# A change to a kernel

A Trainium2 kernel in raw Bass. Each change is traced through the code before it is run; then its result is given, and at the end why.

## The inputs

From the reference program:

~~~python
D_MODEL = 1024
BATCH = 1
SEQ = 1024
DEPTH = 2
N_META = 16
GRID_W = 64
N_MIXERS = 3
RMS_EPS = 1e-6
NA_HEADS = 16
NA_HEAD_DIM = D_MODEL // NA_HEADS
WIN_H = 8
WIN_W = 16
COL_QBLOCK = WIN_W
COL_KBLOCK = 2 * WIN_W
GQA_Q_HEADS = 16
GQA_KV_HEADS = 4
GQA_HEAD_DIM = D_MODEL // GQA_Q_HEADS
Q_BLOCK = 128
ROPE_THETA = 10000.0
ML_HEADS = 4
ML_QK_DIM = D_MODEL // (2 * ML_HEADS)
ML_V_DIM = D_MODEL // ML_HEADS
ML_CHUNK = 64
FFN_RAW = -(-8 * D_MODEL // 3)
FFN_HIDDEN = -(-FFN_RAW // 256) * 256
kernel_name = 'hybrid_natten_gqa_mlstm_encoder'
_drawn_inputs = setup_inputs
def setup_inputs(seed: int = 0) -> dict:
    key = jax.random.key(seed)
    ks = jax.random.split(key, 24)
    f32 = jnp.float32
    n_a = len(range(0, DEPTH, N_MIXERS))
    n_b = len(range(1, DEPTH, N_MIXERS))
    n_c = len(range(2, DEPTH, N_MIXERS))
    def w(k, shape, fan_in):
        return jax.random.normal(k, shape, f32) * (fan_in ** -0.5)
    def gain(k, shape):
        return 1.0 + 0.05 * jax.random.normal(k, shape, f32)
    gqa_cols = (GQA_Q_HEADS + 2 * GQA_KV_HEADS) * GQA_HEAD_DIM
    ml_cols = 2 * ML_HEADS * ML_QK_DIM + 2 * ML_HEADS * ML_V_DIM + 4 * ML_HEADS
    ib = 0.1 * jax.random.normal(ks[15], (n_c, 2, ML_HEADS), f32)
    fb = jnp.linspace(3.0, 6.0, ML_HEADS, dtype=f32) + 0.1 * jax.random.normal(ks[16], (n_c, 2, ML_HEADS), f32)
    c_gate_bias = jnp.stack([ib[:, 0], fb[:, 0], ib[:, 1], fb[:, 1]], axis=1)
    return {
        'x': jax.random.normal(ks[0], (BATCH, SEQ, D_MODEL), f32),
        'meta_tokens': jax.random.normal(ks[1], (N_META, D_MODEL), f32),
        'norm_mix': gain(ks[2], (DEPTH, D_MODEL)),
        'norm_ffn': gain(ks[3], (DEPTH, D_MODEL)),
        'norm_final': gain(ks[4], (D_MODEL,)),
        'a_w_qkv': w(ks[5], (n_a, D_MODEL, 3 * D_MODEL), D_MODEL),
        'a_rel_bias': 0.5 * jax.random.normal(ks[6], (n_a, NA_HEADS, 2 * WIN_H - 1, 2 * WIN_W - 1), f32),
        'a_meta_bias': 0.1 * jax.random.normal(ks[7], (n_a, NA_HEADS, N_META), f32),
        'a_w_o': w(ks[8], (n_a, D_MODEL, D_MODEL), D_MODEL),
        'b_w_qkv': w(ks[9], (n_b, D_MODEL, gqa_cols), D_MODEL),
        'b_q_norm': gain(ks[10], (n_b, GQA_HEAD_DIM)),
        'b_k_norm': gain(ks[11], (n_b, GQA_HEAD_DIM)),
        'b_w_o': w(ks[12], (n_b, D_MODEL, D_MODEL), D_MODEL),
        'c_w_in': w(ks[13], (n_c, D_MODEL, ml_cols), D_MODEL),
        'c_gate_bias': c_gate_bias,
        'c_out_norm': gain(ks[14], (n_c, ML_HEADS * ML_V_DIM)),
        'c_w_o': w(ks[17], (n_c, ML_HEADS * ML_V_DIM, D_MODEL), ML_HEADS * ML_V_DIM),
        'ffn_w1': w(ks[18], (DEPTH, D_MODEL, FFN_HIDDEN), D_MODEL),
        'ffn_w3': w(ks[19], (DEPTH, D_MODEL, FFN_HIDDEN), D_MODEL),
        'ffn_w2': w(ks[20], (DEPTH, FFN_HIDDEN, D_MODEL), FFN_HIDDEN),
    }
def setup_inputs(seed=0):
    import zlib
    import numpy as np
    out = dict(_drawn_inputs(seed))
    spreads = {}
    factors = {'norm_mix': 3.271, 'a_meta_bias': 8.0, 'b_q_norm': 8.0, 'b_k_norm': 8.0}
    for name, (base, spread) in spreads.items():
        noise = np.random.default_rng([zlib.crc32(name.encode()), seed]).standard_normal(out[name].shape)
        drawn = base * np.exp(spread * noise) if base else spread * noise
        out[name] = __import__('jax').numpy.asarray(drawn.astype(out[name].dtype))
    for name, factor in factors.items():
        out[name] = (out[name] * factor).astype(out[name].dtype)
    return out
~~~

## The kernel

This version passes the check below. Parts that the changes do not touch are left out, as marked.

~~~python
from contextlib import ExitStack
import numpy as np
import concourse.bass as bass
from concourse import mybir
from concourse.alu_op_type import AluOpType as ALU
F32 = mybir.dt.float32
F32R = mybir.dt.float32r
BF16 = mybir.dt.bfloat16
ACT = mybir.ActivationFunctionType
AX = mybir.AxisListType
P = 128
D = 1024
KC = D // P
GRID = 1024
META = 16
T = GRID + META
NB = 3
CW = 348
TP = NB * CW
BANKS = [(NB, CW), (2, 512)]
TOK = [TP, GRID]
TW = 9 * P
# ... lines 23 to 27 left out
WC = 32
# ... lines 29 to 31 left out
SN = (WR + 1) * WC
KN = (ROWS + 2) * COLS
HD = 64
# ... lines 35 to 39 left out
FIT = HID // (2 * P)
EPS = 1e-6
NEG = 1e30
# ... lines 43 to 63 stand in the diff
def gqa_order():
    order = []
    for g in range(NG + 1):
        new, old = g < NG, g > 0
# ... lines 68 to 74 left out
def build(nc, A, C, out):
    es = ExitStack()
    with es:
        def sem(name):
            return es.enter_context(nc.semaphore(name))
        def sb(name, shape, dt, stack=None):
# ... lines 81 to 87 stand in the diff
        OB = (5, 3)
        uh = sb("uh", [P, KC, TP], F32R)
# ... lines 90 to 96 left out
        ones = sb("ones", [P, P], F32)
# ... lines 98 to 104 left out
                at = sb("at", [P, 2, TP], F32, st)
# ... lines 106 to 136 left out
        with ExitStack() as st:
# ... lines 138 to 143 left out
            tq = sb("tq", [P, 2, 3, TP], F32, st)
            tn = sb("tn", [P, 2, 3, TP], F32, st)
            nwt = sb("nwt", [P, 2, TP], F32, st)
        with ExitStack() as st:
            ident_r = sb("ident_r", [P, P], F32R, st)
            tqb = sb("tqb", [P, 2, TP], F32, st)
            tkv = sb("tkv", [P, TW], F32, st)
            uhf = uh[:, :, :].rearrange("p k t -> p (k t)")
            ulf = ul[:, :, :].rearrange("p k t -> p (k t)")
            qh = [sb("qh0", [P, QW], F32R, st)[:, :], uhf[:, 0:QW]]
# ... lines 154 to 163 stand in the diff
        s_raw = [sem("raw_slot0_loaded"), sem("raw_slot1_loaded")]
        s_rawk = [sem("raw_slot0_k_loaded"), sem("raw_slot1_k_loaded")]
# ... lines 166 to 180 left out
        s_qsp = [sem(f"qkv_chunk{c}_spilled") for c in range(3)]
        s_qld = sem("qkv_loaded")
        s_vt = sem("gqa_v_transposed")
# ... lines 184 to 193 left out
        s_osp = sem("o_spilled")
# ... lines 195 to 202 left out
        U_NA, U_WO, U_FF, U_GQ = 0, [48, 264], [64, 280], 240
# ... lines 204 to 243 left out
        s_gmem = sem("gqa_float_memory_cleared")
# ... lines 245 to 249 left out
        s_vgh = sem("gqa_v_by_key")
        s_rot = sem("qk_rotated")
        s_gqh = sem("gqa_hi_made")
        s_gql = sem("gqa_lo_made")
        s_mx = sem("max_scores_done")
        s_mr = sem("max_taken")
        s_mrow = sem("max_row_spread")
        s_mset = sem("max_row_set")
        s_sc = sem("gqa_scores_done")
        s_gex = sem("gqa_exp_done")
        s_gpv = sem("gqa_pv_done")
        s_gob = sem("gqa_o_made")
        s_gc2 = sem("k_gain_loaded")
        s_gs1 = sem("gqa_hi_parts")
        s_cs = sem("cosine_part_made")
# ... lines 265 to 270 stand in the diff
            def fetch(n, slot, src):
                if not (isinstance(n, int) and n < 2):
                    sp.wait_ge(s_wrd, n - 1)
                if len(src.shape) == 4:
                    dst = wraw[:, slot, :].rearrange("p (k s c) -> p k s c", s=2, c=HD)
                    sp.dma_start(dst[:, :, 0, :], src[:, :, 0, :]).then_inc(s_rawk[slot], 16)
                    sp.dma_start(dst[:, :, 1, :], src[:, :, 1, :]).then_inc(s_raw[slot], 16)
                    return
                dst = wraw[:, slot, 0:src.shape[1] * P].rearrange("p (k c) -> p k c", c=P)
                sp.dma_start(dst, src).then_inc(s_raw[slot], 16)
            def fetch_chunk(n, w, c0):
                for j in range(2):
                    fetch(n + j, j, w[:, 4 * j:4 * j + 4, bass.ds(c0, P)])
# ... lines 284 to 287 left out
            def fetch_down(n, l, it):
                for m in range(KC):
                    fetch(n + m, m % 2, w_2[l][:, bass.ds(2 * it, 2), P * m:P * m + P])
# ... lines 291 to 316 left out
            for m in range(KC):
                sp.dma_start(h_spill[:, m, :], h[:, m, :]).then_inc(s_hsp, 16)
            fetch_chunk(2, w_qkv, D)
            fetch_chunk(4, w_qkv, 0)
            sp.wait_ge(s_brow, 16 * CB)
            load_bias(0, 0)
            load_bias(0, 1)
            with sp.Fori(0, NPAIR - 1) as p:
                fetch_chunk(6 * p + 6, w_qkv, P * p + (P + 2 * D))
                fetch_chunk(6 * p + 8, w_qkv, P * p + (P + D))
                sp.wait_ge(s_bm, 34 * p + 17)
                load_bias(p + 1, 0)
                fetch_chunk(6 * p + 10, w_qkv, P * p + P)
                sp.wait_ge(s_bm, 34 * p + 34)
# ... lines 331 to 333 left out
            with sp.Fori(0, NG) as g:
                for c in range(2):
                    fetch_chunk(6 * g + (U_GQ + 2 * c), w_qkv_b, 2 * P * g + P * c)
                for j in range(2):
# ... lines 338 to 346 stand in the diff
                sp.wait_ge(s_fca, i + 1)
                sp.wait_ge(s_fcb, i + 1)
                sp.dma_start(out_g[i % 2, :, CB * (i // 2):CB * (i // 2) + CB, :],
                             fin[:, i % 2, :]).then_inc(s_out[i % 2], 16)
            for stored in s_out:
                sp.wait_ge(stored, 16 * 4)
        @block.gpsimd
        def _(po):
            def split(n, slot, loads, w=512):
                po.wait_ge(s_raw[slot], 16 * loads)
                if not (isinstance(n, int) and n < 2):
                    po.wait_ge(s_un, n - 1)
                nc.gpsimd.tensor_tensor(wh[:, slot, 0:w], wraw[:, slot, 0:w],
                                        ones[:, 0:1].to_broadcast([P, w]), ALU.mult).then_inc(s_whi, 1)
                po.wait_ge(s_whi, n + 1)
                nc.gpsimd.tensor_tensor(wl[:, slot, 0:w], wraw[:, slot, 0:w],
                                        wh[:, slot, 0:w].bitcast(F32), ALU.subtract).then_inc(s_wrd, 1)
            def split_pair(n, half, w=512, kv=None):
# ... lines 365 to 369 left out
            def split_ffn(l):
                n0 = U_FF[l]
# ... lines 372 to 433 left out
            def attend_pair(p, more):
# ... lines 435 to 446 left out
                if more:
                    po.wait_ge(s_bm, 34 * p + 34)
                    split(6 * p + 11, 1, 3 * p + 6)
                    pair_meta_bias(p + 1)
            po.wait_ge(s_mbn, 2)
# ... lines 452 to 454 left out
            with po.Fori(0, NPAIR - 1) as p:
# ... lines 456 to 460 left out
            with po.Fori(0, NG - 1) as g:
                split_pair(6 * g + (U_GQ + 2), 3 * g + (U_GQ // 2 + 1))
                split_pair(6 * g + (U_GQ + 4), 3 * g + (U_GQ // 2 + 2), kv=g)
                split_pair(6 * g + (U_GQ + 6), 3 * g + (U_GQ // 2 + 3))
            split_pair(6 * NG + (U_GQ - 4), 3 * NG + (U_GQ // 2 - 2))
# ... lines 466 to 479 stand in the diff
        def _(pe):
            def unit(n, slot, set_, xh, xl, ks_, first, last, l=0):
                nb, cw = BANKS[l]
                pe.wait_ge(s_wrd, n + 1)
                for i, k in enumerate(ks_):
                    a, b = wh[:, slot, P * i:P * i + P], wl[:, slot, P * i:P * i + P]
                    for ti, (w, x) in enumerate(((a, xh), (a, xl), (b, xh))):
                        for c in range(nb):
                            mm = nc.tensor.matmul(
                                PS[:, set_ + c, 0:cw], w, x[k][:, c * cw:(c + 1) * cw],
                                start=(first and i == 0 and ti == 0),
                                stop=(last and i == len(ks_) - 1 and ti == 2))
                mm.then_inc(s_un, 1)
            def dense(n, set_, xh, xl, need, l=0):
                pe.wait_ge(s_df, need)
                for j in range(2):
                    unit(n + j, j, set_, xh, xl, range(4 * j, 4 * j + 4), j == 0, j == 1, l)
            uhc, ulc = [uh[:, k, :] for k in range(KC)], [ul[:, k, :] for k in range(KC)]
            def spread(set_, w, x, l=0):
                nb, cw = BANKS[l]
                for c in range(nb):
                    mm = nc.tensor.matmul(PS[:, set_ + c, 0:cw], w, x[:, c * cw:(c + 1) * cw],
# ... lines 502 to 540 left out
            for i in range(9):
                n = P if i < 8 else META
                pe.wait_ge(s_xl[i], 16)
                for f in range(2):
                    if i:
                        pe.wait_ge(s_xrb if f else s_xra, i)
                    for c in range(4):
                        k = 4 * f + c
                        mm = nc.tensor.transpose(PS[:, 6 + f, c * n:(c + 1) * n],
# ... lines 550 to 569 left out
            def attend_pair(p, more):
                g = 3 * p + G_NA
                dense(6 * p + 4, D0, uhc, ulc, g + 2)
                def scores(u):
                    hd, v = u // 9, u % 9
                    pe.wait_ge(s_sb, TILES * p + max(u - 1, 0))
                    for i, k in enumerate((k3[hd], l3[hd])):
                        if v < 8:
                            j, x = v // 2, v % 2
                            mm = nc.tensor.matmul(PS[:, 6 + u % 2, 0:SN], qs[:, hd, P * v:P * v + P],
                                                  k[:, 5 * x:5 * x + WR + 1, K0[j]:K0[j] + WC],
                                                  start=(i == 0), stop=(i == 1))
                        else:
                            mm = nc.tensor.matmul(PS[:, 6 + u % 2, 0:WC], qs[:, hd, GRID:GRID + P],
                                                  k[:, 0, 0:WC], start=(i == 0), stop=(i == 1))
                    mm.then_inc(s_s, 1)
                def fill(f, tiles):
                    pe.wait_ge(s_tl, FILLS * p + max(f - 1, 0))
                    for c, t in enumerate(tiles):
                        mm = nc.tensor.transpose(PS[:, 3 + f % 2, P * c:P * c + P], t, ident[:, :])
                    mm.then_inc(s_tf, 1)
                def probs(u):
                    v = u % 9
                    pe.wait_ge(s_pr, TILES * p + (u + 1))
                    if v == 8:
                        at_ = [0]
                    elif v % 2:
                        at_ = [384, 0, 128, 256]
                    else:
                        at_ = [WC, WC + 128, WC + 256, 0]
                    fill(6 + u, [pb[:, u % 3, a:a + P] for a in at_])
                def pv(i):
# ... lines 602 to 606 left out
                    if v == 4:
                        for i2, t in enumerate((pmh, pml)):
                            mm = nc.tensor.matmul(PS[:, 5, 0:P], vst[:, 16, hd, :], t[:, :],
# ... lines 610 to 614 left out
                    for i2, t in enumerate((pth, ptl)):
                        parts = [(4 * v + 1, 1, 0, 256), (4 * v + 2, 2, 0, 256), (4 * v, 0, 0, 128),
                                 (4 * v + 3, 3, 128, 256), (16 + v % 2, 3, 0, 128), (16 + v % 2, 0, 128, 256)]
                        for i3, (tile, idx, a, b) in enumerate(parts):
                            mm = nc.tensor.matmul(PS[:, 5, o0 + a:o0 + b], vst[:, tile, hd, :],
# ... lines 620 to 654 left out
            for n, (what, g, c) in enumerate(order):
                set_ = D1 if n % 2 else D0
                if what == "w":
                    dense(6 * g + U_GQ + 2 * c, set_, uhc, ulc, G_GQ + n - 1)
# ... lines 659 to 661 left out
                if what == "sum":
                    pe.wait_ge(s_gsq, 3 * g + 3)
                    for i in range(3):
                        for b in range(NB):
                            mm = nc.tensor.matmul(PS[:, set_ + b, 0:CW], selb[:, i, :],
                                                  tn[:, g % 2, i, b * CW:(b + 1) * CW],
                                                  start=(i == 0), stop=(i == 2))
                    mm.then_inc(s_ga, 1)
                elif what == "spread":
                    pe.wait_ge(s_grc, g + 1)
                    spread(set_, bcb[:, c, :], ssq[:, :]).then_inc(s_ga, 1)
                else:
# ... lines 674 to 741 stand in the diff
            stat(4)
            for i in range(8):
                pe.wait_ge(s_fs, KC * (i // 4 + 1))
                for f in range(2):
                    if i:
                        pe.wait_ge(s_fcb if f else s_fca, i)
                    for c in range(4):
                        mm = nc.tensor.transpose(PS[:, 6 + f, P * c:P * c + P],
                                                 h[:, 4 * f + c, P * i:P * i + P], ident[:, :])
                    mm.then_inc(s_ft, 1)
        @block.scalar
        def _(act):
# ... lines 754 to 858 left out
            def attend_pair(p, more):
# ... lines 860 to 864 left out
                def exp(u):
                    w = SN if u % 9 < 8 else WC
                    act.wait_ge(s_sb, TILES * p + (u + 1))
                    nc.scalar.activation(pb[:, u % 3, 0:w], pb[:, u % 3, 0:w], ACT.Exp,
                                         bias=small[:, u % 3, 0:1], scale=-1.0,
                                         accum_out=small[:, u % 3, 1:2]).then_inc(s_ex, 1)
                def t_hi(u):
                    hd, v = u // 9, u % 9
                    act.wait_ge(s_tf, FILLS * p + (u + 7))
                    bank = 3 + u % 2
# ... lines 875 to 884 left out
                def o_part(i):
                    act.wait_ge(s_pv, 10 * p + (5 * (i // 3) + (2, 4, 5)[i % 3]))
                    act.wait_ge(s_ob, 6 * p + i)
                    n = 512 if i % 3 < 2 else META
                    nc.scalar.activation(otmp[:, 0:n], PS[64:128, 5, 0:n], ACT.Copy).then_inc(s_oa, 1)
# ... lines 890 to 917 left out
                act.dma_start(o_spill[:, bass.ds(p, 1), :].rearrange("p a t -> p (a t)"), ob[:, :]).then_inc(s_osp, 16)
# ... lines 919 to 921 left out
            with act.Fori(0, NPAIR - 1) as p:
# ... lines 923 to 932 left out
                act.dma_start(gnb[64 * e:64 * e + 64, 0:1], A["b_q_norm"].rearrange("a (d b) -> (a d) b", b=1)).then_inc(s_gc, 16)
            act.dma_start(gnb[0:64, 1:2], A["b_k_norm"].rearrange("a (d b) -> (a d) b", b=1)).then_inc(s_gc2, 16)
# ... lines 935 to 942 stand in the diff
                    act.wait_ge(s_df, G_GQ + n + 1)
                    nc.scalar.activation(tn[:, g % 2, c, :], tq[:, g % 2, c, :], ACT.Square).then_inc(s_gsq, 1)
                elif what == "sum":
                    act.wait_ge(s_df, G_GQ + n + 1)
                    nc.scalar.activation(nwt[:, 0, :], ssq[:, :], ACT.Sqrt).then_inc(s_gsr, 1)
# ... lines 948 to 965 stand in the diff
                    nc.scalar.activation(ks[par][0:64, 0:TP], tkv[0:64, 0:TP], ACT.Copy).then_inc(s_gqh, 1)
                elif n == 1:
                    nc.scalar.activation(kx[par][0:64, 0:T], tkv[0:64, 0:T], ACT.Copy).then_inc(s_gs1, 1)
                else:
                    hh, half = divmod(n - 2, 2)
                    c, e = divmod(hh, 2)
                    q = slice(64 * half, 64 * half + 64)
                    nc.scalar.activation(qh[par][q, GRID * hh:GRID * hh + GRID], tqb[64 * e:64 * e + 64, c, 0:GRID],
                                         ACT.Copy).then_inc(s_gs1 if half == 0 else s_gqh, 1)
# ... lines 975 to 1011 stand in the diff
                act.wait_ge(s_ft, 2 * i + 1)
                if i >= 2:
                    act.wait_ge(s_out[i % 2], 16 * (i // 2))
                nc.scalar.activation(fin[:, i % 2, 0:512], PS[:, 6, :], ACT.Copy).then_inc(s_fca, 1)
        @block.vector
        def _(dve):
            def add_square(k, m, buf):
# ... lines 1019 to 1022 left out
                else:
                    dve.wait_ge(s_acc, (KC - 1) * k + m)
                    ins = nc.vector.tensor_tensor(ssq[:, 0:t], ssq[:, 0:t], buf[:, m % 2, 0:t], ALU.add)
                ins.then_inc(s_ssq if m == KC - 1 else s_acc, 1)
                if k < 4:
                    dve.wait_ge(s_uh, KC * k + m + 1)
                    nc.vector.scalar_tensor_tensor(ul[:, m, 0:t], h[:, m, 0:t], gains[:, k, m:m + 1],
                                                   uh[:, m, 0:t].bitcast(F32), op0=ALU.mult,
                                                   op1=ALU.subtract).then_inc(s_ur, 1)
# ... lines 1032 to 1041 left out
            def rsqrt(k, buf):
                dve.wait_ge(s_st, k + 1)
                l = k // 3
                nb, cw = BANKS[l]
# ... lines 1046 to 1051 left out
            def add_to_h(m, set_, need_sem, need, l):
                nb, cw = BANKS[l]
# ... lines 1054 to 1056 left out
            def ffn(l):
# ... lines 1058 to 1079 left out
                k0 = 2 * FIT * l
# ... lines 1081 to 1138 left out
            def attend_pair(p, more):
# ... lines 1140 to 1165 left out
                def t_lo(u):
                    hd, v = u // 9, u % 9
                    bank = 3 + u % 2
# ... lines 1169 to 1220 left out
            for cls, at_ in ((0, 8), (1, 0)):
                nc.vector.tensor_scalar(mbn[:, :, cls, at_:at_ + META],
                                        mb_raw[:, :].rearrange("p (h m) -> p h m", m=META), -1.0, None,
                                        ALU.mult).then_inc(s_mbn, 1)
            take_k(0)
            k_lo(0)
            with dve.Fori(0, NPAIR - 1) as p:
# ... lines 1228 to 1234 left out
            nc.vector.tensor_scalar(gnb[:, 0:1], gnb[:, 0:1], HD ** -0.5, None, ALU.mult).then_inc(s_gnb, 1)
            dve.wait_ge(s_gnb, 1)
            for n, (what, g, c) in enumerate(order):
                set_ = D1 if n % 2 else D0
                aux = sum(w != "w" for w, _, _ in order[:n])
                q = slice(0, 64) if c == 2 else slice(0, P)
                raw, t = tq[q, g % 2, c, :], tn[q, g % 2, c, :]
# ... lines 1242 to 1248 stand in the diff
                dve.wait_ge(s_ga, aux + 1)
                if what == "sum":
                    nc.vector.tensor_scalar(banks(ssq[:, :]), PS[:, set_:set_ + NB, 0:CW], 1.0 / HD, EPS,
                                            ALU.mult, ALU.add).then_inc(s_df, 1)
                    dve.wait_ge(s_gsr, g + 1)
                    refine(ssq[:, :], nwt[:, 0, :], nwt[:, 1, :], 3 + g).then_inc(s_grc, 1)
                elif what == "spread":
                    gain = gnb[q, 1:2] if c == 2 else gnb[q, 0:1]
                    nc.vector.scalar_tensor_tensor(banks(t), banks(raw), gain, PS[q, set_:set_ + NB, 0:CW],
                                                   op0=ALU.mult, op1=ALU.mult).then_inc(s_df, 1)
                    dve.wait_ge(s_df, G_GQ + n + 1)
                    nc.vector.tensor_tensor(raw, t, cosb[q, :], ALU.mult).then_inc(s_cs, 1)
                else:
                    dve.wait_ge(s_cs, sum(w == "spread" for w, _, _ in order[:n]))
                    nc.vector.tensor_tensor(banks(t), PS[q, set_:set_ + NB, 0:CW], banks(sinb[q, :]),
# ... lines 1264 to 1270 stand in the diff
                clear += [qx[par][64:P, a:min(a + 2 * TP, QW)] for a in range(0, QW, 2 * TP)]
                for t in clear:
                    base = 0 if t.shape[0] == P or t.shape[1] < TP and t.shape[0] == 64 else 64
                    nc.vector.tensor_copy(t, zero[base:base + t.shape[0], 0:t.shape[1]]).then_inc(s_gz, 1)
            nc.vector.tensor_copy(ident_r[:, :], ident[:, :]).then_inc(s_gz, 1)
            dve.wait_ge(s_gz, CLEARS - 2)
# ... lines 1277 to 1329 stand in the diff
            for half in (slice(0, GRID // 2), slice(GRID // 2, GRID)):
                for m in range(KC):
                    nc.vector.scalar_tensor_tensor(h[:, m, half], h[:, m, half], gains[:, 4, m:m + 1],
                                                   rstd[:, half], op0=ALU.mult,
                                                   op1=ALU.mult).then_inc(s_fs, 1)
# ... lines 1335 to 1398 left out
~~~

## The check

Each version is built for the chip and then run in the instruction-level simulator with its race detector on. The run must end, and the outputs must be finite and agree with the reference within bounds. A version can fail by a data race, a semaphore race, a deadlock, NaN or inf, wrong values, a read of memory that it has not written, or a refusal by the build. The simulator fills memory that was never written with NaN and refuses most reads of bytes that still belong to an earlier tile.

## Change 1, to the kernel above

~~~diff
--- before.py
+++ after.py
@@ -43,21 +43,25 @@
 NG = 4
 GH = NH // NG
 QB = 512
-NQB = GH * GRID // QB
+NBP = GH * GRID // (2 * QB)
 KT = 9
-STEPS = NQB * KT
+STEPS = NBP * KT
 MT = GH * GRID // P
+BT = MT // NBP
 QW = GH * GRID
 CLEARS = 2 * (4 + -(-QW // (2 * TP))) + 1
 GQ_GROUPS = 10 * NG
-V_AT = [4, 5, 6]
-H_AT = range(10, 60, 5)
-L_AT = [17, 28, 39, 48, 58]
+V_AT = [1, 2, 3]
+H_AT = [3, 5, 7, 10, 12, 14, 16, 19, 21, 23]
+L_AT = [6, 13, 16, 22, 24]
+O_AT = [3, 4]
+SUM_AT = 2
+ROW_AT = [6, 8]
 OR = 5
-M_AT = [0, 2, 4, 6]
-ROW_AT = 8
 PB = 6
-LAG = 4
+LAG = 2
+PADD = 5
+DADD = 3
 ARR, EW = 23, 48
 def banks(ap, l=0):
     return ap.rearrange("p (b c) -> p b c", b=BANKS[l][0])
@@ -81,7 +85,7 @@
             return (stack or es).enter_context(nc.sbuf_tensor(name, shape, dt))
         h_spill = nc.dram_tensor("h_spill", (P, KC, TP), F32, kind="Internal").ap()
         o_spill = nc.dram_tensor("o_spill", (P, KC, TP), F32, kind="Internal").ap()
-        qkv_spill = nc.dram_tensor("qkv_spill", (NG + 1, P, 3, TP), F32, kind="Internal").ap()
+        qkv_spill = nc.dram_tensor("qkv_spill", (NG, P, 3, TP), F32, kind="Internal").ap()
         bias_rows = nc.dram_tensor("bias_rows", (NH, CB, ARR, EW), F32, kind="Internal").ap()
         PS = es.enter_context(nc.psum_tensor("PS", [P, 8, 512], F32))
         D0, D1 = 0, 3
@@ -154,10 +158,12 @@
             qx = [sb("qx0", [P, QW], F32R, st)[:, :], ulf[:, 0:QW]]
             ks = [sb("ks0", [P, TW], F32R, st)[:, :], uhf[:, QW:QW + TW]]
             kx = [sb("kx0", [P, TW], F32R, st)[:, :], uhf[:, QW + TW:QW + 2 * TW]]
-            vg = [sb("vg0", [P, KT, P], F32, st), sb("vg1", [P, KT, P], F32, st)]
-            pf = sb("pf", [P, PB, QB], F32, st)
-            nmx = sb("nmx", [P, 4], F32R, st)
-            rcp = sb("rcp", [64, QB], F32, st)
+            vg = [sb("vg0", [P, KT, HD], F32, st), sb("vg1", [P, KT, HD], F32, st)]
+            pf = sb("pf", [P, PB, 2, QB], F32, st)
+            accp = sb("accp", [P, 2, QB], F32, st)
+            accd = sb("accd", [P, 2, QB], F32, st)
+            nmx = sb("nmx", [P, BT], F32R, st)
+            rcp = sb("rcp", [P, QB], F32, st)
             ob2 = sb("ob2", [P, 2, TP], F32, st)
         s_id = sem("ident_loaded")
         s_const = sem("gains_loaded")
@@ -265,6 +271,9 @@
         s_gnb = sem("q_gain_scaled")
         s_sr = sem("silu_scaled")
         s_grcp = sem("gqa_sums_inverted")
+        s_pacc = sem("gqa_p_added_by_pool")
+        s_dacc = sem("gqa_p_added_by_dve")
+        s_sum = sem("gqa_sums_done")
         block = es.enter_context(nc.Block())
         @block.sync
         def _(sp):
@@ -338,9 +347,9 @@
                     fetch(6 * g + (U_GQ + 4 + j), j, w_kv[:, 4 * j:4 * j + 4, :, bass.ds(HD * g, HD)])
             for m in range(2):
                 fetch_chunk(U_WO[1] + 2 * m, w_o[1], P * m)
-            with sp.Fori(0, NG) as g:
-                sp.wait_ge(s_gob, NQB * g + NQB)
-                sp.dma_start(o_spill[:, bass.ds(2 * g, 2), :], ob2[:, :, :]).then_inc(s_osp, 16)
+            for g in range(NG):
+                sp.wait_ge(s_gob, 2 * NBP * (g + 1))
+                sp.dma_start(o_spill[:, 2 * g:2 * g + 2, :], ob2[:, :, :]).then_inc(s_osp, 16)
             fetch_wo(1, 2)
             fetch_ffn(1)
             for i in range(8):
@@ -466,14 +475,44 @@
             split_pair(6 * NG + (U_GQ - 2), 3 * NG + (U_GQ // 2 - 1), kv=NG - 1)
             split_pair(U_WO[1], U_WO[1] // 2)
             for spilled in s_qsp:
-                po.wait_ge(spilled, 16 * NG + 16)
-            for t in (tkv[:, :], ob2[:, :, :], vg[0][:, KT - 1, HD:P], vg[1][:, KT - 1, HD:P]):
+                po.wait_ge(spilled, 16 * NG)
+            for t in (tkv[:, :], ob2[:, :, :], vg[0][:, KT - 1, :], vg[1][:, KT - 1, :]):
                 nc.gpsimd.memset(t, 0.0).then_inc(s_gmem, 1)
-            for t in vg:
-                nc.gpsimd.memset(t[:, 0:KT - 1, HD:P], 1.0).then_inc(s_gmem, 1)
-            po.wait_ge(s_gmem, 6)
-            for t in vg:
-                nc.gpsimd.memset(t[0:META, KT - 1, HD:P], 1.0).then_inc(s_gmem, 1)
+            def p_sum(n, kt):
+                first = KT * n
+                po.wait_ge(s_gex, 2 * (first + kt + 1))
+                if kt == 1:
+                    if n:
+                        po.wait_ge(s_dacc, DADD * (n - 1) + 2)
+                    nc.gpsimd.tensor_tensor(accp[:, :, :], pf[:, first % PB, :, :], pf[:, (first + 1) % PB, :, :],
+                                            ALU.add).then_inc(s_pacc, 1)
+                    return
+                po.wait_ge(s_pacc, PADD * n + kt - 1)
+                nc.gpsimd.tensor_tensor(accp[:, :, :], accp[:, :, :], pf[:, (first + kt) % PB, :, :],
+                                        ALU.add).then_inc(s_pacc, 1)
+            def lo_part(g, part):
+                par = g % 2
+                po.wait_ge(s_gqh, 5 * g + (part + 1))
+                if part == 0:
+                    nc.gpsimd.tensor_tensor(ks[par][64:128, 0:TP], tkv[0:64, 0:TP],
+                                            ks[par][0:64, 0:TP].bitcast(F32), ALU.subtract).then_inc(s_gql, 1)
+                    return
+                hh = part - 1
+                c, e = divmod(hh, 2)
+                r = slice(64 * e, 64 * e + 64)
+                nc.gpsimd.tensor_tensor(qx[par][0:64, GRID * hh:GRID * hh + GRID], tqb[r, c, 0:GRID],
+                                        qh[par][r, GRID * hh:GRID * hh + GRID].bitcast(F32),
+                                        ALU.subtract).then_inc(s_gql, 1)
+            for g in range(NG):
+                for s in range(STEPS):
+                    bp, kt = divmod(s, KT)
+                    n = NBP * g + bp
+                    if 1 <= kt <= PADD:
+                        p_sum(n, kt)
+                    if s in L_AT and g + 1 < NG:
+                        po.wait_ge(s_pacc, PADD * n + min(kt, PADD))
+                        lo_part(g + 1, L_AT.index(s))
+                        po.wait_ge(s_gql, 5 * (g + 1) + L_AT.index(s) + 1)
             split_wo(1)
             split_ffn(1)
         @block.tensor
@@ -674,68 +713,106 @@
                     pe.wait_ge(s_df, G_GQ + order.index(("spread", g, c)) + 1)
                     spread(set_, rotb[:, :], x).then_inc(s_ga, 1)
             pe.wait_ge(s_gz, CLEARS)
-            def tile_max(g, par, b, i):
-                t = 4 * b + i
-                pe.wait_ge(s_mr, MT * g + t)
-                for c, k0 in enumerate((0, CW, T - CW)):
-                    mm = nc.tensor.matmul(PS[:, c, 0:CW], qh[par][:, P * t:P * t + P],
+            def tile_max(n, i, set_=0):
+                g, bp = divmod(n, NBP)
+                par = g % 2
+                c, half = divmod(bp, 2)
+                q0 = GRID * (2 * c + i // 4) + QB * half + P * (i % 4)
+                if n:
+                    pe.wait_ge(s_mr, BT * n + i)
+                elif i >= 2:
+                    pe.wait_ge(s_mr, i - 1)
+                for j, k0 in enumerate((0, CW, T - CW)):
+                    mm = nc.tensor.matmul(PS[:, set_ + j, 0:CW], qh[par][:, q0:q0 + P],
                                           ks[par][:, k0:k0 + CW], start=True, stop=True)
                 mm.then_inc(s_mx, 1)
-            def max_row(g, b):
-                pe.wait_ge(s_mr, MT * g + (4 * b + 4))
+            def max_row(n, e):
+                pe.wait_ge(s_mr, BT * n + 4 * (e + 1))
                 for i in range(4):
-                    mm = nc.tensor.matmul(PS[:, 4, P * i:P * i + P], nmx[:, i:i + 1].to_broadcast([P, P]),
+                    mm = nc.tensor.matmul(PS[:, 4, P * i:P * i + P],
+                                          nmx[:, 4 * e + i:4 * e + i + 1].to_broadcast([P, P]),
                                           ident_r[:, :], start=True, stop=True)
                 mm.then_inc(s_mrow, 1)
+            def p_sums(n):
+                pe.wait_ge(s_dacc, DADD * (n + 1))
+                pe.wait_ge(s_mset, 2 * min(n + 2, NBP * NG))
+                for e in range(2):
+                    nc.tensor.matmul(PS[64 * e:64 * e + 64, 4, :], ones[:, 0:HD], accd[:, e, :],
+                                     start=True, stop=True).then_inc(s_sum, 1)
             def v_by_key(g, f):
                 pe.wait_ge(s_qld, 48 * g + 48)
-                if f or not isinstance(g, int):
+                if g or f:
                     pe.wait_ge(s_vgh, 3 * g + f)
                 for i, t in enumerate(range(4 * f, min(4 * f + 4, KT))):
                     mm = nc.tensor.transpose(PS[:, 4, P * i:P * i + P], tkv[:, P * t:P * t + P], ident[:, :])
                 mm.then_inc(s_vt, 1)
-            def attend(g, par):
-                pe.wait_ge(s_vgh, 3 * g + 3)
-                for s in range(STEPS + LAG):
-                    b, kt = divmod(s, KT)
-                    if s < STEPS:
-                        pe.wait_ge(s_gex, STEPS * g + max(s - 1, 0))
-                        for i, (k, q) in enumerate(((ks[par], qh[par]), (kx[par], qx[par]))):
-                            if kt == 0 and i:
-                                pe.wait_ge(s_mset, NQB * g + (b + 1))
-                            mm = nc.tensor.matmul(PS[:, 6 + s % 2, :], k[:, P * kt:P * kt + P],
-                                                  q[:, QB * b:QB * b + QB], start=(i == 0), stop=(i == 1))
-                        mm.then_inc(s_sc, 1)
-                        if kt == 0 and b in V_AT:
-                            v_by_key(g + 1, V_AT.index(b))
-                        nb = (g, par, b + 1) if b < NQB - 1 else (g + 1, 1 - par, 0)
-                        if kt == 0 and b == NQB - 1:
-                            pe.wait_ge(s_gql, 5 * g + 10)
-                            pe.wait_ge(s_gqh, 5 * g + 10)
-                        if kt in M_AT:
-                            tile_max(*nb, M_AT.index(kt))
-                        if kt == ROW_AT:
-                            if b in V_AT:
-                                pe.wait_ge(s_vgh, 3 * g + (4 + V_AT.index(b)))
-                            max_row(nb[0], nb[2])
-                    if s >= LAG:
-                        b2, kt2 = divmod(s - LAG, KT)
-                        pe.wait_ge(s_gex, STEPS * g + (s - LAG + 1))
-                        if kt2 == 0:
-                            pe.wait_ge(s_gob, NQB * g + max(b2 - 1, 0))
-                        nc.tensor.matmul(PS[:, OB[b2 % 2], :], vg[par][:, kt2, :], pf[:, (s - LAG) % PB, :],
-                                         start=(kt2 == 0), stop=(kt2 == KT - 1)).then_inc(s_gpv, 1)
+            def scores(s, e):
+                n, kt = divmod(s, KT)
+                g, bp = divmod(n, NBP)
+                par = g % 2
+                c, half = divmod(bp, 2)
+                q0 = GRID * (2 * c + e) + QB * half
+                if s:
+                    pe.wait_ge(s_gex, 2 * s - 1 + e)
+                for i, (k, q) in enumerate(((ks[par], qh[par]), (kx[par], qx[par]))):
+                    if kt == 0 and i:
+                        pe.wait_ge(s_mset, 2 * n + e + 1)
+                    mm = nc.tensor.matmul(PS[:, 6 + e, :], k[:, P * kt:P * kt + P], q[:, q0:q0 + QB],
+                                          start=(i == 0), stop=(i == 1))
+                mm.then_inc(s_sc, 1)
+            def p_v(s):
+                n, kt = divmod(s, KT)
+                par = n // NBP % 2
+                pe.wait_ge(s_gex, 2 * s + 2)
+                if kt == 0 and n >= 2:
+                    pe.wait_ge(s_gob, 2 * (n - 1))
+                for e in range(2):
+                    nc.tensor.matmul(PS[64 * e:64 * e + 64, OB[n % 2], :], vg[par][:, kt, :],
+                                     pf[:, s % PB, e, :], start=(kt == 0), stop=(kt == KT - 1),
+                                     skip_group_check=True).then_inc(s_gpv, 1)
             for f in range(3):
                 v_by_key(0, f)
             pe.wait_ge(s_gql, 5)
             pe.wait_ge(s_gqh, 5)
-            for i in range(4):
-                tile_max(0, 0, 0, i)
             pe.wait_ge(s_vgh, 3)
-            max_row(0, 0)
-            with pe.Fori(0, NG // 2) as i:
-                for par in range(2):
-                    attend(2 * i + par, par)
+            for i in range(BT):
+                tile_max(0, i, 5 * (i % 2))
+                if i == 4:
+                    max_row(0, 0)
+            pe.wait_ge(s_mset, 1)
+            max_row(0, 1)
+            for s in range(NG * STEPS):
+                n, kt = divmod(s, KT)
+                g, bp = divmod(n, NBP)
+                last = n == NBP * NG - 1
+                if bp == 0 and kt == 0:
+                    pe.wait_ge(s_vgh, 3 * g + 3)
+                scores(s, 0)
+                if s >= LAG:
+                    p_v(s - LAG)
+                scores(s, 1)
+                if bp == NBP - 1 and kt == 0 and not last:
+                    pe.wait_ge(s_gql, 5 * g + 10)
+                    pe.wait_ge(s_gqh, 5 * g + 10)
+                if kt < BT and not last:
+                    tile_max(n + 1, kt)
+                if kt == SUM_AT and n:
+                    p_sums(n - 1)
+                if kt == ROW_AT[0] and not last:
+                    if n:
+                        pe.wait_ge(s_grcp, 2 * n)
+                    max_row(n + 1, 0)
+                if kt == ROW_AT[0] + 1 and bp in V_AT and g + 1 < NG:
+                    pe.wait_ge(s_mset, 2 * n + 3)
+                    v_by_key(g + 1, V_AT.index(bp))
+                if kt == ROW_AT[1] and not last:
+                    pe.wait_ge(s_mset, 2 * n + 3)
+                    if bp in V_AT and g + 1 < NG:
+                        pe.wait_ge(s_vgh, 3 * g + (4 + V_AT.index(bp)))
+                    max_row(n + 1, 1)
+            for s in range(NG * STEPS - LAG, NG * STEPS):
+                p_v(s)
+            p_sums(NBP * NG - 1)
             proj_out(1)
             stat(3)
             ffn(1)
@@ -935,8 +1012,6 @@
             def spill_chunk(g, c, n):
                 act.wait_ge(s_rot, n)
                 act.dma_start(qkv_spill[g, :, c, :], tq[:, g % 2, c, :]).then_inc(s_qsp[c], 16)
-                if g == 0:
-                    act.dma_start(qkv_spill[NG, :, c, :], tq[:, 0, c, :]).then_inc(s_qsp[c], 16)
             rots = [(g, c) for what, g, c in order if what == "rot"]
             for n, (what, g, c) in enumerate(order):
                 if what == "w":
@@ -948,18 +1023,20 @@
                 elif what == "rot":
                     spill_chunk(g, c, rots.index((g, c)) + 1)
             for spilled in s_qsp:
-                act.wait_ge(spilled, 16 * NG + 16)
-            act.wait_ge(s_gmem, 8)
+                act.wait_ge(spilled, 16 * NG)
+            act.wait_ge(s_gmem, 4)
             def load(g):
                 for c in range(2):
                     act.dma_start(tqb[:, c, :], qkv_spill[bass.ds(g, 1), :, c, :]
                                   .rearrange("a p t -> (a p) t")).then_inc(s_qld, 16)
                 act.dma_start(tkv[:, 0:TP], qkv_spill[bass.ds(g, 1), :, 2, :]
                               .rearrange("a p t -> (a p) t")).then_inc(s_qld, 16)
-            def set_max(g, par, b):
-                act.wait_ge(s_mrow, NQB * g + (b + 1))
-                nc.scalar.activation(qx[par][64:65, QB * b:QB * b + QB], PS[64:65, 4, :],
-                                     ACT.Copy).then_inc(s_mset, 1)
+            def set_max(n, e):
+                g, bp = divmod(n, NBP)
+                c, half = divmod(bp, 2)
+                q0 = GRID * (2 * c + e) + QB * half
+                act.wait_ge(s_mrow, 2 * n + e + 1)
+                nc.scalar.activation(qx[g % 2][64:65, q0:q0 + QB], PS[64:65, 4, :], ACT.Copy).then_inc(s_mset, 1)
             def hi_part(g, par, n):
                 if n == 0:
                     act.wait_ge(s_qld, 48 * g + 48)
@@ -975,37 +1052,47 @@
             def v_copy(g, par, f):
                 act.wait_ge(s_vt, 3 * g + f + 1)
                 n = min(4, KT - 4 * f)
-                nc.scalar.activation(vg[par][:, 4 * f:4 * f + n, 0:HD],
+                nc.scalar.activation(vg[par][:, 4 * f:4 * f + n, :],
                                      PS[:, 4, 0:P * n].rearrange("p (t d) -> p t d", t=n)[:, :, HD:P],
                                      ACT.Copy).then_inc(s_vgh, 1)
-            def attend(g, par):
-                act.wait_ge(s_gql, 5 * g + 5)
-                act.wait_ge(s_gqh, 5 * g + 5)
-                act.wait_ge(s_vt, 3 * g + 3)
-                load(g + 1)
-                for s in range(STEPS):
-                    b, kt = divmod(s, KT)
-                    act.wait_ge(s_sc, STEPS * g + (s + 1))
-                    act.wait_ge(s_gpv, STEPS * g + (s - PB + 1) if s >= PB else STEPS * g)
-                    q = slice(0, META) if kt == KT - 1 else slice(0, P)
-                    nc.scalar.activation(pf[q, s % PB, :], PS[q, 6 + s % 2, :], ACT.Exp).then_inc(s_gex, 1)
-                    if kt == ROW_AT:
-                        set_max(*((g, par, b + 1) if b < NQB - 1 else (g + 1, 1 - par, 0)))
-                    if s in H_AT:
-                        hi_part(g + 1, 1 - par, H_AT.index(s))
-                    if kt == 1 and b in V_AT:
-                        v_copy(g + 1, 1 - par, V_AT.index(b))
+            def exp(s, e):
+                kt = s % KT
+                act.wait_ge(s_sc, 2 * s + e + 1)
+                if s >= PB and e == 0:
+                    act.wait_ge(s_gpv, 2 * (s - PB + 1))
+                    n0, kt0 = divmod(s - PB, KT)
+                    if kt0 <= PADD:
+                        act.wait_ge(s_pacc, PADD * n0 + max(kt0, 1))
+                    else:
+                        act.wait_ge(s_dacc, DADD * n0 + (1 if kt0 < KT - 1 else DADD))
+                q = slice(0, META) if kt == KT - 1 else slice(0, P)
+                nc.scalar.activation(pf[q, s % PB, e, :], PS[q, 6 + e, :], ACT.Exp).then_inc(s_gex, 1)
             load(0)
             act.wait_ge(s_gz, CLEARS)
             for n in range(10):
                 hi_part(0, 0, n)
             for f in range(3):
                 v_copy(0, 0, f)
-            set_max(0, 0, 0)
-            with act.Fori(0, NG // 2) as i:
-                for par in range(2):
-                    attend(2 * i + par, par)
-            act.wait_ge(s_mset, NQB * NG + 1)
+            set_max(0, 0)
+            set_max(0, 1)
+            for s in range(NG * STEPS):
+                n, kt = divmod(s, KT)
+                g, bp = divmod(n, NBP)
+                at_ = s % STEPS
+                if at_ == 0 and g + 1 < NG:
+                    act.wait_ge(s_gql, 5 * g + 5)
+                    act.wait_ge(s_gqh, 5 * g + 5)
+                    act.wait_ge(s_vt, 3 * g + 3)
+                    load(g + 1)
+                exp(s, 0)
+                exp(s, 1)
+                if kt in ROW_AT and n < NBP * NG - 1:
+                    set_max(n + 1, ROW_AT.index(kt))
+                if g + 1 < NG:
+                    if at_ in H_AT:
+                        hi_part(g + 1, (g + 1) % 2, H_AT.index(at_))
+                    if kt == ROW_AT[0] + 1 and bp in V_AT:
+                        v_copy(g + 1, (g + 1) % 2, V_AT.index(bp))
             proj_out(1)
             ffn(1)
             for i in range(8):
@@ -1242,7 +1329,7 @@
                 if what == "w":
                     dve.wait_ge(s_un, 6 * g + (U_GQ + 2 * c + 2))
                     if g >= 2:
-                        dve.wait_ge(s_qsp[c], 16 * g)
+                        dve.wait_ge(s_qsp[c], 16 * (g - 1))
                     nc.vector.tensor_tensor(banks(tq[:, g % 2, c, :]), PS[:, set_:set_ + NB, 0:CW],
                                             banks(rstd[:, :]), ALU.mult).then_inc(s_df, 1)
                     continue
@@ -1264,7 +1351,7 @@
                                             ALU.mult).then_inc(s_df, 1)
                     dve.wait_ge(s_df, G_GQ + n + 1)
                     nc.vector.tensor_tensor(raw, raw, t, ALU.add).then_inc(s_rot, 1)
-            dve.wait_ge(s_gmem, 8)
+            dve.wait_ge(s_gmem, 4)
             zero = ob2[:, :, :].rearrange("p a t -> p (a t)")
             for par in range(2):
                 clear = [ks[par][:, TP:TW], kx[par][0:64, T:TW], kx[par][64:P, :]]
@@ -1277,53 +1364,68 @@
             for par in range(2):
                 nc.vector.tensor_scalar(kx[par][64:65, 0:T], zero[64:65, 0:T], 1.0, None,
                                         ALU.add).then_inc(s_gz, 1)
-            def take_max(g, b, i):
-                t = 4 * b + i
-                dve.wait_ge(s_mx, MT * g + (t + 1))
-                dve.wait_ge(s_mrow, NQB * g + b)
-                nc.vector.tensor_reduce(nmx[:, i:i + 1], PS[:, 0:3, 0:CW], AX.XY, ALU.max,
+            def take_max(n, i, set_=0):
+                dve.wait_ge(s_mx, BT * n + i + 1)
+                if n:
+                    dve.wait_ge(s_mrow, 2 * n)
+                nc.vector.tensor_reduce(nmx[:, i:i + 1], PS[:, set_:set_ + 3, 0:CW], AX.XY, ALU.max,
                                         negate=True).then_inc(s_mr, 1)
-            def lo_part(g, par, n):
-                dve.wait_ge(s_gqh, 5 * g + (n + 1))
-                if n == 0:
-                    nc.vector.tensor_tensor(ks[par][64:128, 0:TP], tkv[0:64, 0:TP],
-                                            ks[par][0:64, 0:TP].bitcast(F32), ALU.subtract).then_inc(s_gql, 1)
+            def lo_part(part):
+                dve.wait_ge(s_gqh, part + 1)
+                if part == 0:
+                    nc.vector.tensor_tensor(ks[0][64:128, 0:TP], tkv[0:64, 0:TP],
+                                            ks[0][0:64, 0:TP].bitcast(F32), ALU.subtract).then_inc(s_gql, 1)
                     return
-                hh = n - 1
+                hh = part - 1
                 c, e = divmod(hh, 2)
                 r = slice(64 * e, 64 * e + 64)
-                nc.vector.tensor_tensor(qx[par][0:64, GRID * hh:GRID * hh + GRID], tqb[r, c, 0:GRID],
-                                        qh[par][r, GRID * hh:GRID * hh + GRID].bitcast(F32),
+                nc.vector.tensor_tensor(qx[0][0:64, GRID * hh:GRID * hh + GRID], tqb[r, c, 0:GRID],
+                                        qh[0][r, GRID * hh:GRID * hh + GRID].bitcast(F32),
                                         ALU.subtract).then_inc(s_gql, 1)
-            def attend(g, par):
-                def o_block(b):
-                    dve.wait_ge(s_gpv, STEPS * g + KT * (b + 1))
+            def sum_last_full(n):
+                first = KT * n
+                dve.wait_ge(s_gex, 2 * (first + KT - 1))
+                if n:
+                    dve.wait_ge(s_sum, 2 * n)
+                nc.vector.tensor_tensor(accd[:, :, :], pf[:, (first + KT - 3) % PB, :, :],
+                                        pf[:, (first + KT - 2) % PB, :, :], ALU.add).then_inc(s_dacc, 1)
+            def sum_rest(n):
+                dve.wait_ge(s_dacc, DADD * n + 1)
+                dve.wait_ge(s_pacc, PADD * (n + 1))
+                nc.vector.tensor_tensor(accd[:, :, :], accd[:, :, :], accp[:, :, :], ALU.add).then_inc(s_dacc, 1)
+                dve.wait_ge(s_dacc, DADD * n + 2)
+                dve.wait_ge(s_gex, 2 * KT * (n + 1))
+                nc.vector.tensor_tensor(accd[0:META, :, :], accd[0:META, :, :],
+                                        pf[0:META, (KT * n + KT - 1) % PB, :, :], ALU.add).then_inc(s_dacc, 1)
+            def o_part(n, part):
+                g, bp = divmod(n, NBP)
+                c, half = divmod(bp, 2)
+                cols = slice(part * QB // 2, part * QB // 2 + QB // 2)
+                a = QB * half + cols.start
+                dve.wait_ge(s_sum, 2 * (n + 1))
+                nc.vector.reciprocal(rcp[:, cols], PS[:, 4, cols]).then_inc(s_grcp, 1)
+                dve.wait_ge(s_gpv, 2 * KT * (n + 1))
+                if bp == 0:
                     dve.wait_ge(s_osp, 16 * g + 16 * KC)
-                    bank = OB[b % 2]
-                    nc.vector.reciprocal(rcp[:, :], PS[64:128, bank, :]).then_inc(s_grcp, 1)
-                    dve.wait_ge(s_grcp, NQB * g + (b + 1))
-                    hh, half = divmod(b, 2)
-                    c, e = divmod(hh, 2)
-                    nc.vector.tensor_tensor(ob2[64 * e:64 * e + 64, c, QB * half:QB * half + QB],
-                                            PS[0:64, bank, :], rcp[:, :], ALU.mult).then_inc(s_gob, 1)
-                for s in range(STEPS):
-                    b, kt = divmod(s, KT)
-                    if kt in M_AT:
-                        take_max(*((g, b + 1) if b < NQB - 1 else (g + 1, 0)), M_AT.index(kt))
-                    if s in L_AT:
-                        if s == L_AT[0]:
-                            dve.wait_ge(s_gpv, STEPS * g)
-                        lo_part(g + 1, 1 - par, L_AT.index(s))
-                    if b and kt == LAG:
-                        o_block(b - 1)
-                o_block(NQB - 1)
-            for n in range(5):
-                lo_part(0, 0, n)
-            for i in range(4):
-                take_max(0, 0, i)
-            with dve.Fori(0, NG // 2) as i:
-                for par in range(2):
-                    attend(2 * i + par, par)
+                dve.wait_ge(s_grcp, 2 * n + part + 1)
+                nc.vector.tensor_tensor(ob2[:, c, a:a + QB // 2], PS[:, OB[n % 2], cols], rcp[:, cols],
+                                        ALU.mult).then_inc(s_gob, 1)
+            for part in range(5):
+                lo_part(part)
+            for i in range(BT):
+                take_max(0, i, 5 * (i % 2))
+            for n in range(NBP * NG):
+                for kt in range(KT):
+                    if kt < BT and n + 1 < NBP * NG:
+                        take_max(n + 1, kt)
+                    if kt == 0 and n:
+                        sum_rest(n - 1)
+                    if kt in O_AT and n:
+                        o_part(n - 1, O_AT.index(kt))
+                sum_last_full(n)
+            sum_rest(NBP * NG - 1)
+            o_part(NBP * NG - 1, 0)
+            o_part(NBP * NG - 1, 1)
             proj_out(1)
             ffn(1)
             dve.wait_ge(s_rs, 5)
~~~

### Trace

1. Hunks in order.
 - Constants: NBP = 4*1024/1024 = 4, STEPS = 36, BT = 8, PB = 6, LAG = 2, and new trip tables.
 - `qkv_spill` loses a row; `vg` narrows to 64 columns, `pf` doubles, `accp` and `accd` are new, and `nmx` and `rcp` change shape.
 - Three semaphores are added.
 - SP stores `ob2` per group in a static loop.
 - Pool gets four memsets, `p_sum`, and `lo_part` for later groups.
 - PE gets paired heads (banks 6/7), PV in halves of bank 5 or 3, sums in bank 4, and maxima in banks 0-2.
 - ACT gets paired exps and a static loop; the extra spill goes.
 - DVE gets new waits, `sum_last_full`, `sum_rest` and `o_part`.

2. Space. Growth is `pf` 12288 + `accp` 4096 + `accd` 4096 + 16 for `nmx`, less 4608 for `vg`: 15888 bytes per partition. The stack is reused with the attention stack before it, whose size and the place of `h` are in left-out lines, so no total can be formed.

3. Spills. Does `16 * (g - 1)` still protect `tq`? Formerly group 0 posted 32 per chunk, so g=2 waited for 32 = group 0. Now group 0 posts 16 and g=2 waits for 16; g=3 waits for 32 = groups 0 and 1. The old and new thresholds name the same transfers. The final waits of 64 match four spills, and `load` only runs for g up to 3, so row 4 is not read.

4. Memsets. Pool posts 4 on `s_gmem`; ACT and DVE both wait for 4. The ones columns are gone, and nothing now reads them. `v_copy` writes all of `vg[:, 8, :]` from zero-padded `tkv` for tile 8, and `pf` rows 16-127 in that step are finite leftovers: s=8 uses slot 2, fully written at s=2.

5. First maxima. `tile_max(0, i, 5*(i%2))` uses banks 0-2 and 5-7. At i=2, `s_mr >= 1` frees banks 0-2; at i=3, `s_mr >= 2` frees 5-7. Can `scores(0,0)` hit bank 6 while it is reduced? `max_row(0,1)` before it waits for `s_mr >= 8`. It also waits for `s_mset >= 1`, so bank 4 is clear. In trip n=0, `tile_max(1,0)` waits for 8 and `take_max(1,0)` for `s_mrow >= 2`, so `nmx` has been read.

6. Scores and exps. Exp (s,e) is number 2s+e+1. `scores(s,0)` waits for 2s-1, exp (s-1,0), on bank 6; `scores(s,1)` waits for 2s, on bank 7. The first kt also waits for `2*n+e+1` maxima before the second matmul. Column q0 = 1024*(2c+e)+512*half agrees among `tile_max`, `scores` and `set_max`.

7. Slots of `pf`. Exp s=6 waits for `s_gpv >= 2` and `s_pacc >= 1`, the add reading tiles 0 and 1. s=12 (tile 6) and s=13 (tile 7) wait for `s_dacc >= 1`; s=14 (tile 8) waits for 3. All three readers, PE, Pool and DVE, are therefore covered. Sums: Pool covers tiles 0-5 in five adds; DVE adds 6+7, then `accp`, then rows 0-15 of tile 8. That is all nine tiles once.

8. Are `accp` and `accd` reused safely? `p_sum(n,1)` waits for `DADD*(n-1)+2`, the add that reads `accp`. `sum_last_full(n)` waits for `s_sum >= 2n`, the matmuls that read `accd`. Each further add waits on its own previous increment.

9. Bank 4, block n. At kt=2 `p_sums(n-1)` waits for `s_mset >= 2(n+1)`, both copies of this block's rows. DVE inverts at `s_sum >= 2n`. At kt=6 `max_row(n+1,0)` waits for `s_grcp >= 2n`; at kt=7 the transpose waits for `s_mset >= 2n+3`; at kt=8 `max_row(n+1,1)` waits for that and for `s_vgh`. For n=15 no `max_row` intervenes: final `p_sums(15)` needs `s_dacc >= 48`, and those DVE adds are issued after `o_part(14,1)` has waited for its reciprocal. No overlap appears.

10. PV. Do the two open groups in one bank destroy each other's sums? Outputs are partitions 0-63 and 64-127, and the Trainium skill's PSUM page says a first matmul clears bits only over the quadrants written. So head 1's start leaves head 0 intact; `skip_group_check` is set, and the start partitions 0 and 64 are legal column tiles. Bank reuse at n>=2 waits for `s_gob >= 2(n-1)`, both halves of block n-2. `o_part` has one PSUM input and one SBUF input.

11. Pool `lo_part`. The operands are SBUF only, both inputs start at the same partition, and the output starts at 64 or 0. The Trainium skill does not state a Pool rule against such a shift between input and output. Is the buffer free? At s=6, `s_pacc >= 20g+5` implies exps of group g, hence PE is past group g-1, which used that parity. The Pool then waits on `s_gqh`: H_AT yields counts 1..5 at ACT steps 3, 10, 14, 19, 23, while Pool asks at 6, 13, 16, 22, 24. DVE's first five `s_gql` increments precede `load(1)`, hence precede Pool's.

12. Hang check. PE at s=27 of a group asks for `s_gql >= 5g+10`; Pool supplies it at 24, after ACT's step 23. Exp 23 needs only tile 17, which DVE's `sum_rest` reads in block 2 at kt=0, after PE's `tile_max` of that step. `take_max(n+1,7)` comes from PE kt=7 of block n, and `sum_last_full(n)` follows; exp of block n+1 kt=3 needs it, while PE has by then passed kt=7. `p_sums` at kt=2 needs `sum_rest(n-1)`, whose exps and Pool adds are earlier. Nothing circles.

13. Loading and output. `load(g+1)` waits for `s_gql`, `s_gqh` and `s_vt` of group g, the readers of `tqb` and `tkv`. SP stores at `8(g+1)` on `s_gob`; `o_part` with bp=0 waits for `16g+128` on `s_osp` before rewriting `ob2`. Four stores remain, so later counts hold. The weight fetches before this loop need only `split_pair(264)`, still ahead of Pool's attention loop.

14. Weighing. No printed line leaves an access unordered, a count short or a tile unsummed. The riskiest new access is the exp overwriting a `pf` slot with three readers, closed by the `s_gpv`, `s_pacc` and `s_dacc` waits. What remains open is the space total and the Pool partition shift. The forecast is a pass.

Verdict before the run: it passes the check (chance of passing: 80 in 100).

### Result

The version passed the check. It also gave the right result on a Trainium2 chip.

## Why change 1 passed

A near version failed with a data race:

~~~text
RaceCondition: Serialization hazard (Pool instruction with Q7 core 4 writing SBUF partitions 64-79 then Pool instruction with Q7 core 0 writing SBUF partitions 64-79): the earlier instruction is Pool instruction #928 and engine Pool is only synchronized with Pool instructions through #927 when the current instruction issues; two Q7 cores both reading, or both writing, the same 16 SBUF partitions at the same time can corrupt data and hang the Pool engine (seen on trn2 hardware). Make the Pool engine wait for the earlier instruction's completion before it issues the current one.
Earlier instruction:
[cut]
~~~

From that version to this one:

~~~diff
--- before.py
+++ after.py
@@ -54,5 +54,5 @@
 V_AT = [1, 2, 3]
 H_AT = [3, 5, 7, 10, 12, 14, 16, 19, 21, 23]
-L_AT = [6, 13, 17, 22, 24]
+L_AT = [6, 13, 16, 22, 24]
 O_AT = [3, 4]
 SUM_AT = 2
@@ -507,8 +507,11 @@
                 for s in range(STEPS):
                     bp, kt = divmod(s, KT)
+                    n = NBP * g + bp
                     if 1 <= kt <= PADD:
-                        p_sum(NBP * g + bp, kt)
+                        p_sum(n, kt)
                     if s in L_AT and g + 1 < NG:
+                        po.wait_ge(s_pacc, PADD * n + min(kt, PADD))
                         lo_part(g + 1, L_AT.index(s))
+                        po.wait_ge(s_gql, 5 * (g + 1) + L_AT.index(s) + 1)
             split_wo(1)
             split_ffn(1)
~~~

The easiest place to break is Pool's `lo_part` between two `p_sum` adds. `p_sum` writes `accp[:, :, :]` from partition 0, so Q7 core 4 writes partitions 64-79. Part 0 of `lo_part` writes `ks[par][64:128, 0:TP]`, and cores are counted from the operand's start, so core 0 writes 64-79. The buffers differ, so no data dependence orders the two.

The deciding rule comes from the message: two cores writing the same 16 partitions at once can corrupt data and hang Pool. The skill's GPSIMD page adds that consecutive Pool instructions are no barrier between cores.

The near version had no wait on the preceding add. Its message gives core 4, then core 0, both writing 64-79, with Pool synchronized only through #927. The pair is likely the add at kt=5 (#928) and part 0 at s=6.

Here `po.wait_ge(s_pacc, PADD * n + min(kt, PADD))` asks for 5 at n=0, kt=6, so that add has completed. `po.wait_ge(s_gql, 5 * (g + 1) + L_AT.index(s) + 1)` then asks for 6 before the next add, at s=10, can issue. It also covers parts 2 and 4, which read from partition 64. Removing either wait alone is not run.

The trace in hindsight. The outcome was reached without the cause that the near version shows: no step asked which Q7 core serves which partitions. Step 11 came closest. It recounted `s_pacc >= 20g+5` correctly but used it only to free the buffer, left out the trailing `s_gql` wait, and left the partition shift open. Step 14 ranked the `pf` overwrite as riskiest.

Step 2 could form no space total, and step 13 leaned on the left-out body of `split_pair`. The build settles the space doubt. The simulator pass closes the ordering of this version, and the separate chip run gave the right result with the shifted Pool operands.

To carry over. When work moves to Pool with operands that start at partition 64 between full-height Pool instructions, count the Q7 cores from each operand's start and look for a completion wait both before and after, even where the buffers differ.
